# A change to a kernel

A Trainium2 kernel in raw Bass. Each change is traced through the code before it is run; then its result is given, and at the end why.

## The inputs

From the reference program:

~~~python
D_MODEL = 1024
BATCH = 1
SEQ = 1024
DEPTH = 1
DEC_BATCH = 1
DEC_SEQ = 64
PAST_LEN = 512
CHUNK = 64
CONV_W = 4
D_RNN = 1024
RG_BLOCKS = 8
RG_BW = D_RNN // RG_BLOCKS
RG_C = 8.0
D_ML = 2 * D_MODEL
H_ML = 8
DH_IN = D_ML // H_ML
DK = 128
DV = 256
D_FF = 4 * D_MODEL
EPS = 1e-6
IN_SIZES = (D_RNN, D_RNN, D_ML, D_ML, H_ML, H_ML, D_MODEL, D_MODEL)
D_IN_TOTAL = 2 * D_RNN + 2 * D_ML + 2 * H_ML + 2 * D_MODEL
kernel_name = 'hawk_mlstm_parallel_streaming_step'
~~~

The reference program's inputs, by name, type and shape:

~~~text
x_prompt: float32 [1, 1024, 1024]
x_sample: float32 [1, 64, 1024]
state_rglru_conv: float32 [1, 1, 3, 1024]
state_rglru_h: float32 [1, 1, 1024]
state_mlstm_conv: float32 [1, 1, 3, 2048]
state_mlstm_C: float32 [1, 1, 8, 256, 128]
state_mlstm_n: float32 [1, 1, 8, 128]
state_mlstm_m: float32 [1, 1, 8]
norm_mix: float32 [1, 1024]
w_in: float32 [1, 1024, 8208]
b_if: float32 [1, 16]
conv_rglru_w: float32 [1, 4, 1024]
conv_rglru_b: float32 [1, 1024]
rglru_wa: float32 [1, 8, 128, 128]
rglru_ba: float32 [1, 1024]
rglru_wx: float32 [1, 8, 128, 128]
rglru_bx: float32 [1, 1024]
rglru_lambda: float32 [1, 1024]
conv_mlstm_w: float32 [1, 4, 2048]
conv_mlstm_b: float32 [1, 2048]
mlstm_wq: float32 [1, 8, 256, 128]
mlstm_wk: float32 [1, 8, 256, 128]
mlstm_wv: float32 [1, 8, 256, 256]
w_branch_a: float32 [1, 1024, 1024]
w_branch_b: float32 [1, 2048, 1024]
w_out: float32 [1, 1024, 1024]
norm_mlp: float32 [1, 1024]
w_mlp_up: float32 [1, 1024, 4096]
w_mlp_down: float32 [1, 4096, 1024]
norm_final: float32 [1024]
~~~

## The kernel

This version passes the check below. Parts that the changes do not touch are left out, as marked.

~~~python
from contextlib import ExitStack
import numpy as np
import concourse.bass as bass
from concourse import mybir
F32 = mybir.dt.float32
F32R = mybir.dt.float32r
ACT = mybir.ActivationFunctionType
ALU = mybir.AluOpType
P = 128
D_MODEL = 1024
SEQ = 1024
DEC_SEQ = 64
# ... lines 13 to 22 left out
KB = D_MODEL // P
# ... lines 24 to 37 left out
CHUNK = 512
# ... lines 39 to 49 left out
W_GB = W_HEAD + PER_HEAD * LAST_HEAD + 2
GBS = KB - 1
W_OUT = W_GB + 2 * GBS
# ... lines 53 to 56 left out
D_PER_HEAD = 14
D_GB = D_HEAD + D_PER_HEAD * HEADS - 4
D_EARLY = D_GB
B_GROUPS = 2
B_UNITS = 4 * B_GROUPS
D_OUT = D_GB + 2 * KB
# ... lines 63 to 73 left out
A_GB, B_GB = A_HD + 4 * LAST_HEAD + 2, B_HD + 4 * LAST_HEAD + 2
A_WO, B_WO = A_GB + (GBS + 1) // 2, B_GB + GBS // 2
# ... lines 76 to 86 left out
FORMS = 7
B11, T1, T2, B21, T3, B22, T4 = range(FORMS)
P5, P6, P2, P7, P1, P3, P4 = range(1, FORMS + 1)
# ... lines 90 to 96 left out
QUARTERS = 7
# ... lines 98 to 118 left out
STORED = {B11: 0, T3: 1, B21: 2, B22: 3, T1: 4, T2: 5, T4: 6}
STORED_HI = {T1: 7, T4: 8}
KEPT = FORMS + len(SPLIT)
# ... lines 122 to 136 left out
XC, R, I, TH, G, SQ, H, GG = range(8)
IG, LF, EM, FF, MASK, MM, AR, EE = range(8)
ROWS_DVE, ROWS_ACT = 18, 7
FREE = 1
# ... lines 141 to 157 left out
def build(nc, x_t, small_d, rowmask_d, w_d, c0_d, rows_d, mixa_d, y_d, conv_d, hlast_d, c_d, n_d, m_d):
    outer = ExitStack()
    sb_in = lambda st, name, shape, dt=F32: st.enter_context(nc.sbuf_tensor(name, shape, dt))
    sb = lambda name, shape, dt=F32: sb_in(outer, name, shape, dt)
    sem = lambda name: outer.enter_context(nc.semaphore(name))
    ps = outer.enter_context(nc.psum_tensor("ps", [P, 8, BANK], F32))
    slot_a, slot_b = ps[:, 0:3, 0:TW], ps[:, 3:6, 0:TW]
    slots = [slot_a, slot_b]
    with ExitStack() as st:
        u_hi = sb_in(st, "u_hi", [P, KB, COLS], F32R)
        u_lo = sb_in(st, "u_lo", [P, KB, COLS], F32R)
    with ExitStack() as st:
        low = [[sb_in(st, f"form{f}_{part}", [P, 4, HALF], F32R) for part in ("hi", "lo")] for f in range(4)]
    with ExitStack() as st:
        last_x = sb_in(st, "last_x", [P, KB, 2, MC], F32R)
    with ExitStack() as st:
        b_low = [[sb_in(st, f"bform{f}_{part}", [P, 4, HB], F32R) for part in ("hi", "lo")] for f in range(4)]
    with ExitStack() as st:
# ... lines 176 to 178 left out
    w_raw = sb("w_raw", [P, 2, CHUNK])
    w_hi = sb("w_hi", [P, 2, CHUNK], F32R)
    w_lo = sb("w_lo", [P, 2, CHUNK], F32R)
    small = sb("small", [P, S_COLS])
# ... lines 183 to 188 stand in the diff
    hso = sb("hso", [P, KB, 2])
    nso = sb("nso", [P, HEADS, 2])
    mso = sb("mso", [HEADS, 2])
    less = sb("less", [P, KB])
    with ExitStack() as st:
        p0 = sb_in(st, "p0", [P, 4, COLS])
    with ExitStack() as st:
# ... lines 196 to 202 left out
        with ExitStack() as st2:
            rx_hi = sb_in(st2, "rx_hi", [P, COLS], F32R)
            rx_lo = sb_in(st2, "rx_lo", [P, COLS], F32R)
# ... lines 206 to 232 left out
    z_rows = acc[:, 0:2, :]
    with ExitStack() as st:
        b_high = [[sb_in(st, f"bform{f}_{part}", [P, 4, HB], F32R) for part in ("hi", "lo")] for f in range(4, 7)]
        b_rows = sb_in(st, "b_rows", [P, ROW_BUFS, COLS])
# ... lines 237 to 242 stand in the diff
        b_raw21 = sb_in(st, "b_raw21", [P, CHUNK])
# ... lines 244 to 249 stand in the diff
    with ExitStack() as st:
        act_hi = sb_in(st, "act_hi", [P, KB, COLS], F32R)
        act_lo = sb_in(st, "act_lo", [P, KB, COLS], F32R)
        tmp = sb_in(st, "tmp", [P, 4, COLS])
    with ExitStack() as st:
# ... lines 255 to 287 left out
    w_his = [w_hi[:, 0, :], w_hi[:, 1, :], hi2[:], hi3[:]]
    w_los = [w_lo[:, 0, :], w_lo[:, 1, :], lo2[:], lo3[:]]
# ... lines 290 to 292 left out
    res_t = [tmp[:, 0, 0:HALF]] * 3 + [tmp[:, 2, 0:HALF]]
    res_s = [tmp[:, 1, 0:HALF]] * 3 + [stage[:, 0, 0:HALF]]
    last_t3 = stage[:, 2, 0:HALF]
    squares = [tmp[:, 2, 0:MC]] * (KB - 1) + [stage[:, 1, 0:MC]]
# ... lines 297 to 304 stand in the diff
    kz = bc[:, 2, :]
    vt3 = vt[:].rearrange("p (c v) -> p c v", v=VW)
    conv1, conv2 = vt[:, 0:COLS], vt[:, COLS:2 * COLS]
    s_small, s_rowmask, s_raw0, s_raw1 = sem("small_in"), sem("rowmask_in"), sem("raw0_in"), sem("raw1_in")
# ... lines 309 to 311 left out
    s_chunk = sem("chunk_multiplied")
    s_drA, s_drB = sem("slot_a_drained"), sem("slot_b_drained")
    s_dr = [s_drA, s_drB]
# ... lines 315 to 318 left out
    s_sq, s_ssum, s_norm, s_std, s_rstd, s_nhi, s_nlo = [sem(n) for n in (
# ... lines 320 to 332 left out
    ao_st = [sem(f"mix_a_stored{j}") for j in range(2)]
# ... lines 334 to 346 left out
    g_sig, g_st = sem("gb_sigmoid"), sem("gb_stored")
# ... lines 348 to 355 left out
    r_raw22 = [sem(f"mlp_raw22_{j}") for j in range(2)]
    w_add, v_hi, v_lo = sem("weights_combined"), sem("weight_form_hi"), sem("weight_form_split")
    s_mm, s_snap, s_q = sem("product_done"), sem("partial_copied"), sem("quarter_out")
# ... lines 359 to 369 left out
    forms_d = nc.dram_tensor("hid_forms", (DOWN_GROUPS * KEPT, P, 4, HALF), F32, kind="Internal").ap()
# ... lines 371 to 396 left out
    def index(group, r, product):
        q = FORMS * 4 * group + FORMS * r + product
        if isinstance(group, int) and 4 * group + r == UNITS - 1 and product in (P3, P4):
            q -= 1
        return q
# ... lines 402 to 449 left out
    def last_raw_in(c):
        return [(r_raw11, 16 * UNITS + B_RAWS), (r_raw12, 16 * UNITS + B_RAWS), (r_raw21, 16 * UNITS + B_RAWS), (r_raw22[0], 8 * UNITS + B_RAWS // 2)][c % 4]
    def last_rstd(lo, hi, blocks):
        return rstd[:, lo:hi].rearrange("p (a c) -> p a c", a=1).broadcast_to([P, blocks, hi - lo])
    def b_index(t, product):
        q = FORMS * t + product
        if t == B_UNITS - 1 and product in (P3, P4):
            q -= 1
        return q
    def b_p1(t):
# ... lines 460 to 465 stand in the diff
        if k < 12:
            return b_rows[:, k % ROW_BUFS, :], h_in[k % ROW_BUFS], 16 * (k // ROW_BUFS) + 16
        return b_end_rows[:, k - 12, :], h_in[3], 64
    def loop(eng, n, body):
        with eng.Fori(0, n) as i:
            body(i)
    @block.sync
    def _(sp):
        sp.dma_start(w_raw[:, 0, :], w_d[0]).then_inc(s_raw[0], 16)
        sp.dma_start(small[:, S_GAIN:], small_d[:, S_GAIN:]).then_inc(s_x[0], 16)
        for j in range(KB):
# ... lines 477 to 479 left out
            elif j == 1:
# ... lines 481 to 487 left out
        def fetch(j, c, at):
            src = w_d[at:at + 1] if isinstance(at, int) else w_d[bass.ds(sp.snap(at), 1)]
            sp.wait_ge(s_wlo, j - 1)
            sp.dma_start(w_raw[:, c, :], src.rearrange("a p m -> p (a m)")).then_inc(s_raw[c], 16)
# ... lines 492 to 525 left out
        def raw(dst, n, inc):
            src = w_d[n:n + 1] if isinstance(n, int) else w_d[bass.ds(sp.snap(n), 1)]
            sp.dma_start(dst, src.rearrange("a p m -> p (a m)")).then_inc(inc, 16)
        def b_raw(dst, t, part, inc):
            group, r = divmod(t, 4)
            for first, end in ((0, 3), (3, 4)):
                at = D_HEAD + D_PER_HEAD * (4 * group + first) + (6 if 4 * group + first == LAST_HEAD else 10) + r
                src = w_d[at:at + D_PER_HEAD * (end - first - 1) + 1:D_PER_HEAD, :, part * P:(part + 1) * P]
                sp.dma_start(dst[:, first * P:end * P].rearrange("p (a m) -> p a m", m=P),
                             src.rearrange("a p m -> p a m")).then_inc(inc, 16)
        def b_load(f):
            sp.dma_start(b_form[f][1][:].bitcast(F32), y_forms_d[B_AT[f], :, 0:4, :]).then_inc(s_x[f + 1], 16)
        def b_row_load(k):
            dst, done, _ = b_row_buf(k)
            sp.dma_start(dst, (mixa_d if k % 2 else gbs_d)[k // 2]).then_inc(done, 16)
# ... lines 541 to 544 left out
        sp.wait_ge(s_chunk, W_GB)
# ... lines 546 to 548 left out
        b_load(T1)
        b_raw(b_raw21[:], 0, 2, r_raw21)
# ... lines 551 to 553 left out
        b_load(T2)
        gb_fetch(8, 10)
        sp.wait_ge(t_st, 16 * HEADS)
        b_raw(b_raw22[0][:], 0, 3, r_raw22[0])
# ... lines 558 to 561 left out
        sp.wait_ge(s_wlo, W_GB + 13)
        b_raw(raw11, 0, 0, r_raw11)
        sp.wait_ge(s_chunk, W_GB + 12)
        b_load(B21)
# ... lines 566 to 601 stand in the diff
        def late22_11(group, r):
            u, start = 4 * group + r, isinstance(group, int) and group == 0
            first, second = weights_at(group, r)
            if start and r == 0:
                sp.wait_ge(e_xy, 32 * 6)
                sp.wait_ge(e_zs, 32 * 3)
            else:
                sp.wait_ge(v_lo, FORMS * (u - 2) + P4 + 1 + B_PRODUCTS)
            raw(raw22s[r % 2], second + 1, r_raw22[r % 2])
            if start and r == 0:
                sp.wait_ge(s_wlo, W_MLP - 1)
            else:
                sp.wait_ge(w_add, 4 * u - 1 + B_ADDS)
            raw(raw11, first, r_raw11)
        def late21_12(group, r):
            u, start = 4 * group + r, isinstance(group, int) and group == 0
            first, second = weights_at(group, r)
            if not (start and r == 0):
                sp.wait_ge(v_lo, index(group, r, P7) - FORMS + 1 + B_PRODUCTS)
# ... lines 621 to 623 left out
            else:
                sp.wait_ge(w_add, 4 * u + B_ADDS)
# ... lines 626 to 633 left out
        def first_weights():
# ... lines 635 to 637 left out
            sp.wait_ge(s_chunk, W_MLP)
            late_forms(0)
            sp.wait_ge(w_add, 3 + B_ADDS)
# ... lines 641 to 645 left out
            sp.wait_ge(v_lo, index(0, 1, P7) - FORMS + 1 + B_PRODUCTS)
            raw(raw21, second, r_raw21)
            late_form(2, 1)
            sp.wait_ge(w_add, 4 + B_ADDS)
# ... lines 650 to 653 left out
        def up_weights(group):
            for r in range(4):
                u = 4 * group + r
                first = 32 * group + (D_MLP + 2 * r)
                sp.wait_ge(v_lo, index(group, r, P4) - 2 * FORMS + 1 + B_PRODUCTS)
                raw(raw22s[r % 2], first + 9, r_raw22[r % 2])
                sp.wait_ge(w_add, 4 * u - 1 + B_ADDS)
                raw(raw11, first, r_raw11)
                sp.wait_ge(v_lo, index(group, r, P7) - FORMS + 1 + B_PRODUCTS)
                raw(raw21, first + 8, r_raw21)
                sp.wait_ge(w_add, 4 * u + B_ADDS)
# ... lines 665 to 692 left out
        for c in range(2 * KB):
            if c < 2:
                sp.wait_ge(w_add, 4 * UNITS - 1 + c + B_ADDS)
            elif c < 4:
                sp.wait_ge(v_lo, index(ALL_GROUPS - 1, 3, P7) + 1 + B_PRODUCTS)
# ... lines 698 to 718 left out
    def _(pool):
# ... lines 720 to 723 left out
        def split(c, j, first):
            pool.wait_ge(s_raw[c], 16 * j + 16)
            if not first:
                pool.wait_ge(s_chunk, 2 * j + c - 1)
            nc.gpsimd.tensor_tensor(w_hi[:, c, :], w_raw[:, c, :], one, ALU.mult).then_inc(s_whi, 1)
# ... lines 729 to 738 left out
        pool.wait_ge(s_chunk, 2)
# ... lines 740 to 766 left out
            split(0, j + 4, False)
            split(1, j + 4, False)
        loop(pool, HEADS, head_chunks)
        for j in range(W_GB // 2 + 4, W_OUT // 2):
# ... lines 771 to 777 stand in the diff
            nc.gpsimd.tensor_tensor(out, x, y, op).then_inc(w_add, 1)
        def b_sum1(t):
            pool.wait_ge(r_raw21, 32 * t + 32)
            pool.wait_ge(r_raw22[t % 2], 32 * (t // 2) + 32)
            b_combine(b_sum[:], b_raw21[:], b_raw22[t % 2][:], ALU.add)
        def b_sum3(t):
            pool.wait_ge(r_raw11, 32 * t + 32)
            pool.wait_ge(w_add, 4 * t + 1)
            b_combine(b_raw21[:], raw11, b_raw21[:], ALU.subtract)
        def b_sum2(t):
            pool.wait_ge(v_lo, b_index(t, P5) + 1)
            b_combine(b_sum[:], b_sum[:], raw11, ALU.subtract)
        def b_sum4(t):
            pool.wait_ge(r_raw12, 32 * t + 32)
            pool.wait_ge(v_lo, b_index(t, P6) + 1)
            b_combine(b_sum[:], raw12, b_sum[:], ALU.subtract)
        def b_next(t):
            b_sum1(t)
            b_sum3(t)
            b_weight_lo(b_index(t, P5), b_sum[:])
            b_sum2(t)
            b_weight_lo(b_index(t, P6), b_sum[:])
            b_weight_lo(b_index(t, P2), raw12)
        b_weight_lo(0, raw11)
        b_next(0)
        for t in range(B_UNITS):
            final = t == B_UNITS - 1
            b_sum4(t)
            b_weight_lo(b_index(t, P7), b_raw21[:])
            if not final:
                b_weight_lo(b_p1(t + 1), raw11)
            b_weight_lo(b_index(t, P3), b_sum[:])
            b_weight_lo(b_index(t, P4), b_raw22[t % 2][:])
            if not final:
# ... lines 812 to 818 stand in the diff
            split(1, i + (W_OUT // 2 + 1), False)
        loop(pool, KB - 1, out_chunks)
        def lo(group, r, product, src):
            q, s = index(group, r, product), slot_of(group, r, product)
            pool.wait_ge(v_hi, q + 1 + B_PRODUCTS)
            nc.gpsimd.tensor_tensor(w_los[s], src, w_his[s].bitcast(F32), ALU.subtract).then_inc(v_lo, 1)
        def combine(out, a, b, op):
            nc.gpsimd.tensor_tensor(out, a, b, op).then_inc(w_add, 1)
        def sum1(group, r):
            u = 4 * group + r
            pool.wait_ge(r_raw21, 16 * u + 16 + B_RAWS)
            pool.wait_ge(r_raw22[r % 2], 32 * group + (16 * (r // 2) + 16) + B_RAWS // 2)
            combine(wsum[:], raw21, raw22s[r % 2], ALU.add)
        def sum3(group, r):
            pool.wait_ge(r_raw11, 16 * (4 * group + r) + 16 + B_RAWS)
            pool.wait_ge(w_add, 4 * (4 * group + r) + 1 + B_ADDS)
            combine(raw21, raw11, raw21, ALU.subtract)
        def sum2(group, r):
            pool.wait_ge(v_lo, index(group, r, P5) + 1 + B_PRODUCTS)
            combine(wsum[:], wsum[:], raw11, ALU.subtract)
        def sum4(group, r):
            pool.wait_ge(r_raw12, 16 * (4 * group + r) + 16 + B_RAWS)
            pool.wait_ge(v_lo, index(group, r, P6) + 1 + B_PRODUCTS)
            combine(wsum[:], raw12, wsum[:], ALU.subtract)
        def unit(group, r, final=False):
# ... lines 844 to 849 left out
            if not final:
                pool.wait_ge(v_lo, index(group, r, P3) + 1 + B_PRODUCTS)
# ... lines 852 to 859 left out
        def first_unit():
# ... lines 861 to 866 left out
            pool.wait_ge(v_lo, index(0, 0, P3) + 1 + B_PRODUCTS)
# ... lines 868 to 873 left out
        pool.wait_ge(v_hi, 1 + B_PRODUCTS)
        nc.gpsimd.tensor_tensor(w_los[0], raw11, w_his[0].bitcast(F32), ALU.subtract).then_inc(v_lo, 1)
# ... lines 876 to 878 left out
        pool.wait_ge(s_chunk, W_MLP)
# ... lines 880 to 904 left out
    def _(pe):
        def weight_block(slot, k, last_k, chunk, ws, off, last, rhs_hi, rhs_lo, before=None, done=None, parts=None):
            if chunk is not None:
                pe.wait_ge(s_wlo, chunk + 1)
            if before is not None:
                before(k)
            hi, lo = (w[:, off:off + P] for w in parts or (w_hi[:, ws, :], w_lo[:, ws, :]))
            terms = list(enumerate(((hi, rhs_hi), (hi, rhs_lo), (lo, rhs_hi))))
            order = [(n, t) for n in range(3) for t in range(TILES)]
            for n, t in order:
                w, r = terms[n][1]
                mm = nc.tensor.matmul(slots[slot][:, t, :], w, r(k)[:, t * TW:(t + 1) * TW],
                                      start=(k == 0 and n == 0), stop=(k == last_k and n == 2))
            if last:
                mm.then_inc(s_chunk, 1)
            elif k == last_k and done is not None:
                mm.then_inc(done, 1)
        def product(slot, blocks, rhs_hi, rhs_lo, before=None, done=None):
            for k, (chunk, ws, off, last) in enumerate(blocks):
                weight_block(slot, k, len(blocks) - 1, chunk, ws, off, last, rhs_hi, rhs_lo, before, done)
        def full(chunk):
            return [(chunk + k // 4 if k % 4 == 0 else None, k // 4, (k % 4) * P, k % 4 == 3) for k in range(KB)]
# ... lines 927 to 945 left out
        def first_block():
# ... lines 947 to 949 left out
            for n, (w, x) in enumerate(((hi, u_hi), (lo, u_hi), (hi, u_lo))):
                if n == 2:
                    pe.wait_ge(s_nlo, 1)
# ... lines 953 to 955 left out
        def first_xr(k):
            pe.wait_ge(s_nlo, k + 1)
# ... lines 958 to 1005 left out
        def ao(i):
            for half in range(2):
                pe.wait_ge(s_dr[half], (A_AO, B_AO)[half] + i)
                product(half, full(W_WPA + 4 * i + 2 * half), lambda k: ya_hi[:, k, :], lambda k: ya_lo[:, k, :],
                        before=lambda k: pe.wait_ge(r_ylo, k + 1 + FREE))
# ... lines 1011 to 1026 left out
        def head(h, final=False):
# ... lines 1028 to 1030 left out
            product(0, [(c0, 0, 0, False), (None, 0, P, False)], *C,
                    before=lambda k: pe.wait_ge(m_clo, 2 * h + k + 1), done=s_k_mm)
# ... lines 1033 to 1059 left out
            mm.then_inc(s_chunk, 1)
# ... lines 1061 to 1101 left out
        loop(pe, LAST_HEAD, head)
        head(LAST_HEAD, True)
        for i in range(GBS - 2):
            pe.wait_ge(s_dr[i % 2], (A_GB, B_GB)[i % 2] + i // 2)
            product(i % 2, full(W_GB + 2 * i), *U)
        for c in range(4):
            i = GBS - 2 + c % 2
            if c < 2:
                pe.wait_ge(s_dr[i % 2], (A_GB, B_GB)[i % 2] + i // 2)
            for k in range(4):
# ... lines 1112 to 1118 stand in the diff
                    pe.wait_ge(b_flo, b_lo_at(group, f, k // 2))
                w_h, w_l = (w[:, k * P:(k + 1) * P] for w in (b_his[s], b_los[s]))
                for n, (l, x) in enumerate(((w_h, b_form[f][0]), (w_h, b_form[f][1]), (w_l, b_form[f][0]))):
                    for lo, hi in HBT:
                        mm = nc.tensor.matmul(out[:, lo:hi], l, x[:, k, lo:hi],
                                              start=(k == 0 and n == 0), stop=(k == 3 and n == 2))
            mm.then_inc(s_mm, 1)
        b_multiply(0, B11, 0)
        pe.wait_ge(s_drA, A_WO)
        for t in range(B_UNITS):
            group, final = t // 4, t == B_UNITS - 1
            if t:
                pe.wait_ge(s_q, QUARTERS * t - 2)
            b_multiply(b_index(t, P5), T1, group)
            if t:
                pe.wait_ge(s_snap, t + 1)
            else:
                pe.wait_ge(s_drB, B_WO)
            b_multiply(b_index(t, P6), T2, group)
            if t:
                pe.wait_ge(s_q, QUARTERS * t - 1)
            b_multiply(b_index(t, P2), B21, group)
            if t:
                pe.wait_ge(s_q, QUARTERS * t)
            else:
                pe.wait_ge(s_snap, 1)
            b_multiply(b_index(t, P7), T3, group)
            pe.wait_ge(s_q, QUARTERS * t + 2)
            if not final:
                b_multiply(b_p1(t + 1), B11, (t + 1) // 4)
            b_multiply(b_index(t, P3), B22, group)
            pe.wait_ge(s_q, QUARTERS * t + 3)
# ... lines 1151 to 1161 stand in the diff
            for k in range(4):
                if ready is not None:
                    for made, count in ready(f, k):
                        pe.wait_ge(made, count)
# ... lines 1166 to 1170 left out
            mm.then_inc(s_mm, 1)
        def mean_square(group, r):
            b = 2 * slot_of(group, r, P4)
# ... lines 1174 to 1181 left out
        def unit(group, r, ready, ready_next, final=False):
            u = 4 * group + r
            start = isinstance(group, int) and group == 0
            if not (start and r == 0):
                pe.wait_ge(s_q, QUARTERS * u - 2 + B_QUARTERS)
            multiply(group, r, P5, ready)
            if not (start and r == 0):
                pe.wait_ge(s_snap, u + 1 + B_UNITS)
            multiply(group, r, P6, ready)
            if not (start and r == 0):
                pe.wait_ge(s_q, QUARTERS * u - 1 + B_QUARTERS)
            multiply(group, r, P2, ready)
            if start and r == 0:
                pe.wait_ge(s_snap, 1 + B_UNITS)
            else:
                pe.wait_ge(s_q, QUARTERS * u + B_QUARTERS)
            multiply(group, r, P7, ready)
            pe.wait_ge(s_q, QUARTERS * u + 2 + B_QUARTERS)
            if not final:
                multiply(group, r, P1, ready_next)
            if start and r in (1, 2):
                pe.wait_ge(s_q, QUARTERS * u + 3 + B_QUARTERS)
                mean_square(group, r)
            multiply(group, r, P3, ready)
            pe.wait_ge(s_q, QUARTERS * u + 3 + B_QUARTERS)
# ... lines 1207 to 1224 left out
        pe.wait_ge(v_lo, 1 + B_PRODUCTS)
        for k in range(4):
            pe.wait_ge(s_nlo, LO_AT[0, B11, k])
# ... lines 1228 to 1232 left out
        mm.then_inc(s_mm, 1)
# ... lines 1234 to 1254 left out
        for n in range(LAST_BANKS):
            if n % 2 == 0:
                pe.wait_ge(s_q, QUARTERS * (UNITS - 1) + (3, 5)[n // 2] + B_QUARTERS)
# ... lines 1258 to 1268 left out
        for k in range(0, KB, 2):
            pe.wait_ge(s_nlo, LO_LAST + k + 2)
# ... lines 1271 to 1294 left out
    def _(act):
        def a(out, in_, f, inc, **kw):
            nc.scalar.activation(out, in_, f, **kw).then_inc(inc, 1)
# ... lines 1298 to 1317 left out
        act.wait_ge(s_chunk, W_RG + 3)
        nc.scalar.activation(as3(rpre[:, TAIL:]), slots[RG_SLOT[0][XR]], ACT.Copy).then_inc(s_dr[RG_SLOT[0][XR]], 1)
# ... lines 1320 to 1328 left out
        def gates_out(n, half):
            wa, wx = RG_SLOT[half][WA], RG_SLOT[half][WX]
            act.wait_ge(s_r_mm, n + 1)
            nc.scalar.activation(as3(acc[:, R, :]), slots[wa], ACT.Sigmoid, bias=rp[:, 5:6]).then_inc(s_dr[wa], 1)
            act.wait_ge(s_chunk, W_RG + 7 * n + 7)
            nc.scalar.activation(as3(acc[:, I, :]), slots[wx], ACT.Sigmoid, bias=rp[:, 6:7]).then_inc(s_dr[wx], 1)
# ... lines 1335 to 1341 left out
        def rg(i, half, last):
# ... lines 1343 to 1356 left out
            if last:
                act.wait_ge(s_chunk, W_EARLY + 2)
                nc.scalar.activation(as3(rpre[:, 0:COLS]), slot_a, ACT.Copy).then_inc(s_drA, 1)
# ... lines 1360 to 1387 left out
        def ga_load(n, half):
            src = mixa_d[n:n + 1] if isinstance(n, int) else mixa_d[bass.ds(n, 1)]
            act.dma_start(ga[:, half, :], src.rearrange("a p c -> p (a c)")).then_inc(ga_in[half], 16)
        act.wait_ge(ga_st, 16 * KB)
        act.wait_ge(s_chunk, W_EARLY)
        for half in range(2):
            ga_load(half, half)
        def ao(i, half, last=False):
# ... lines 1396 to 1399 left out
            act.wait_ge(s_dr[half], (A_AO, B_AO)[half] + i + 1)
            act.dma_start(dst, ga[:, half, :]).then_inc(ao_st[half], 16)
            if not last:
                act.wait_ge(ao_st[half], 16 * i + 16)
# ... lines 1404 to 1435 left out
        def load_head(h):
            one = bass.ds(h, 1)
            src = rows_d[one].rearrange("a r c -> a (r c)")
            act.dma_start(bc[:, 0:2, :].rearrange("p r c -> p (r c)"),
                          src[:, 0:2 * COLS].broadcast_to([P, 2 * COLS])).then_inc(m_bc, 16)
            act.dma_start(csm[:, 0:DV], c0_d[one].rearrange("a p v -> p (a v)")).then_inc(m_c0, 16)
        act.wait_ge(s_chunk, W_X0 + 2)
        act.wait_ge(w_st, 48)
        for half in range(2):
            act.wait_ge(ao_st[half], 16 * KB // 2)
# ... lines 1446 to 1450 left out
        def head(h, last):
            c0 = W_HEAD + PER_HEAD * h
            em_row = rows_d[bass.ds(h, 1)].rearrange("a r c -> a (r c)")[:, 2 * COLS:]
            for cb in range(2):
                act.wait_ge(s_dr[cb], (A_HD, B_HD)[cb] + 4 * h)
                a(z_rows[:, cb, :], z_rows[:, cb, :], ACT.Sigmoid, m_zs)
            act.wait_ge(s_k_mm, h + 1)
            nc.scalar.activation(as3(kz), slot_a, ACT.Copy).then_inc(s_drA, 1)
            act.wait_ge(s_chunk, c0 + 1)
# ... lines 1460 to 1474 left out
            nc.scalar.activation(vt3[:, 0:6, 0:DV], some_v(0, 6), ACT.Copy).then_inc(s_drA, 1)
            act.wait_ge(s_va, 2 * h + 2)
            nc.scalar.activation(vt3[:, 6:7, 0:DV], some_v(3, 1), ACT.Copy).then_inc(m_vt6, 1)
            act.wait_ge(s_chunk, c0 + 2)
            nc.scalar.activation(vt3[:, 7:NCH, 0:DV], some_v(4, NCH - 7), ACT.Copy).then_inc(s_drB, 1)
# ... lines 1480 to 1506 left out
        loop(act, LAST_HEAD, lambda h: head(h, False))
        head(LAST_HEAD, True)
        def gate_store(n, row, count):
            a(acc[:, row, :], acc[:, row, :], ACT.Sigmoid, g_sig)
            act.wait_ge(g_sig, count)
            act.dma_start(gbs_d[n], acc[:, row, :]).then_inc(g_st, 16)
        def gb_out(i):
            act.wait_ge(s_dr[i % 2], (A_GB, B_GB)[i % 2] + i // 2 + 1)
            gate_store(i + 1, GB_ROW[i], i + 2)
        def b_form_hi(g, f):
            act.wait_ge(s_x[f + 1], 16 * g + 32)
            for half in range(2):
                hi, lo = (part[:, 2 * half:2 * half + 2, :] for part in b_form[f])
                a(hi, lo.bitcast(F32), ACT.Copy, b_fhi)
        def b_load(f):
            act.dma_start(b_form[f][1][:].bitcast(F32), y_forms_d[B_AT[f], :, 4:8, :]).then_inc(s_x[f + 1], 16)
# ... lines 1523 to 1529 stand in the diff
        gb_out(1)
        b_form_hi(0, B11)
        gb_out(2)
        b_form_hi(0, T1)
        gb_out(3)
        b_form_hi(0, T2)
# ... lines 1536 to 1540 left out
        act.wait_ge(w_add, 1)
        act.wait_ge(s_chunk, W_GB + 13)
        b_weight_hi(b_index(0, P5), b_sum[:])
        gb_out(5)
        b_form_hi(0, B21)
        act.wait_ge(w_add, 3)
        act.wait_ge(s_chunk, W_GB + 14)
# ... lines 1548 to 1552 left out
        def b_copy1(t):
            act.wait_ge(s_mm, b_p1(t) + 1)
            if t > 4:
                act.wait_ge(b_acc, 4 * (t - 5) + 2)
            elif t:
                act.wait_ge(s_q, QUARTERS * (t - 1) + 3)
            a(b_snap1[:], b_pairs[b_slot(b_p1(t))], ACT.Copy, s_snap)
        def mix_hi(n):
            act.wait_ge(f_row, 2 * n + 2)
            a(act_hi[:, n, :], acc[:, n, :], ACT.Copy, s_nhi)
        def b_step(t, step):
            if (t, step) == (0, 1):
                b_form_hi(0, B22)
            elif (t, step) == (0, 2):
                b_form_hi(0, T4)
            elif (t, step) == (2, 5):
                act.wait_ge(y_st, 32 * HEADS)
                act.wait_ge(t_st, 16 * HEADS)
                b_load(B11)
            elif t == 3 and step in (1, 2, 3):
                if step == 1:
# ... lines 1574 to 1597 stand in the diff
            final = t == B_UNITS - 1
            act.wait_ge(w_add, 4 * t + 2)
            b_weight_hi(b_index(t, P7), b_raw21[:])
            b_step(t, 0)
# ... lines 1602 to 1605 left out
            act.wait_ge(w_add, 4 * t + 4)
            b_weight_hi(b_index(t, P3), b_sum[:])
            b_step(t, 2)
            act.wait_ge(r_raw22[t % 2], 32 * (t // 2) + 32)
            b_weight_hi(b_index(t, P4), b_raw22[t % 2][:])
            b_step(t, 3)
            if not final:
                act.wait_ge(w_add, 4 * t + 5)
# ... lines 1614 to 1616 left out
                act.wait_ge(w_add, 4 * t + 7)
# ... lines 1618 to 1624 left out
        act.wait_ge(s_nlo, KB + KB)
        for half in range(2):
# ... lines 1627 to 1629 left out
        def w_form(group, r, product, src):
            q, s = index(group, r, product), slot_of(group, r, product)
            act.wait_ge(s_mm, q - WSLOTS + 1 + B_PRODUCTS)
# ... lines 1633 to 1637 left out
        def late_store(f, part, j, src, inc):
            act.dma_start(late_d[late_at(f, part) + j], src).then_inc(inc, 16)
        def upper(j):
            p, n = 2 * j, j
            act.wait_ge(s_dr[0], A_WO + j + 1)
# ... lines 1643 to 1652 left out
        def lower_hi(j):
            n = 4 + j
            act.wait_ge(s_dr[1], B_WO + j + 1)
# ... lines 1656 to 1658 left out
        def lower(j):
# ... lines 1660 to 1669 left out
            act.wait_ge(s_nlo, LO_AT[0, T2, j])
# ... lines 1671 to 1691 left out
        act.wait_ge(s_chunk, W_MLP - 1)
        a(w_his[0], raw11, ACT.Copy, v_hi)
        act.wait_ge(w_add, 1 + B_ADDS)
        act.wait_ge(s_chunk, W_MLP)
        a(w_his[1], wsum[:], ACT.Copy, v_hi)
        lower_hi(3)
        act.wait_ge(w_add, 3 + B_ADDS)
# ... lines 1699 to 1704 left out
        act.wait_ge(w_add, 2 + B_ADDS)
# ... lines 1706 to 1708 left out
        act.wait_ge(s_mm, 1 + B_PRODUCTS)
# ... lines 1710 to 1716 left out
        def store(group, r):
            act.wait_ge(h_step, STEPS * (4 * group + r) + STEPS)
            for src, first, n in ((hid_q[r % 2], 0, 4), (hid_t[r % 2], 4, 3), (hid_h[r % 2], 7, 2)):
                dst = forms_d[bass.ds(KEPT * group + first, n)][:, :, r, :]
                act.dma_start(dst.rearrange("f p c -> p f c"), src).then_inc(h_st[r % 2], 16)
# ... lines 1722 to 1727 left out
        def relu2(group, r, i):
            u, ap = 4 * group + r, hid_out(group, r)[(0, 3)[i]]
            act.wait_ge(s_q, QUARTERS * u + (3, 4)[i] + B_QUARTERS)
# ... lines 1731 to 1747 left out
        def load_split(v, f):
# ... lines 1749 to 1751 left out
            for part in range(2):
                src = forms_d[KEPT * (v - 1) + (STORED[f] if part else STORED_HI[f])]
                act.dma_start(form[f][part][:].bitcast(F32), src).then_inc(done, 16)
# ... lines 1755 to 1771 left out
        def last_weight(c):
            if c in (0, 1, 6):
                act.wait_ge(s_mm, index(ALL_GROUPS - 1, 3, {0: P2, 1: P7, 6: P3}[c]) + 1 + B_PRODUCTS)
            elif c == 10:
                act.wait_ge(s_mm, PRODUCTS + B_PRODUCTS)
# ... lines 1777 to 1782 left out
        def free1(group, r):
# ... lines 1784 to 1786 left out
            else:
                act.wait_ge(s_q, QUARTERS * u + 3 + B_QUARTERS)
        def unit(group, r, between=None, final=False):
            u, n = 4 * group + r, following(group, r)
            between = between if between is not None else (lambda step: None)
            act.wait_ge(w_add, 4 * u + 2 + B_ADDS)
# ... lines 1793 to 1798 left out
            act.wait_ge(w_add, 4 * u + 4 + B_ADDS)
            w_form(group, r, P3, wsum[:])
            between(2)
            act.wait_ge(r_raw22[r % 2], 32 * group + (16 * (r // 2) + 16) + B_RAWS // 2)
            w_form(group, r, P4, raw22s[r % 2])
            between(3)
            if not final:
                act.wait_ge(w_add, 4 * u + 5 + B_ADDS)
                w_form(*n, P5, wsum[:])
                between(4)
                act.wait_ge(s_mm, index(group, r, P1) + 1 + B_PRODUCTS)
                free1(group, r)
                copy1(u + 1, bank(group, r, P1))
                act.wait_ge(w_add, 4 * u + 7 + B_ADDS)
# ... lines 1813 to 1821 left out
        act.wait_ge(w_add, 4 + B_ADDS)
        w_form(0, 0, P3, wsum[:])
        act.wait_ge(r_raw22[0], 16 + B_RAWS // 2)
# ... lines 1825 to 1953 left out
    def _(dve):
# ... lines 1955 to 2003 left out
        for k, step in enumerate(steps[1:]):
# ... lines 2005 to 2132 left out
        dve.wait_ge(s_chunk, W_GATES + 2)
# ... lines 2134 to 2146 left out
        def ao(i, half):
            n = 2 * i + half
            dve.wait_ge(ao_sig, n + 1)
            dve.wait_ge(s_chunk, W_WPA + 2 * n + 2)
# ... lines 2151 to 2164 left out
        def xm(h, chunk, drained, between=lambda step: None, first=False):
            V.tensor_copy(bp[:].rearrange("p a b -> p (a b)"), small[:, bass.ds(16 * h + S_ML, 16)])\
                .then_inc(m_bp, 1)
            def xm_out(cb):
                dve.wait_ge(s_chunk, chunk + 2 * cb + 2)
# ... lines 2170 to 2172 left out
            for cb in range(2):
                other = between if cb else (lambda step: None)
                dve.wait_ge(s_dr[cb], drained[cb])
# ... lines 2176 to 2205 left out
        def z_out(h, chunk):
            for cb in range(2):
                dve.wait_ge(s_chunk, chunk + 2 * cb + 2)
# ... lines 2209 to 2294 left out
        def gb_out(i):
            dve.wait_ge(s_chunk, W_GB + 2 * i + 2 + (i == GBS - 2))
# ... lines 2297 to 2319 left out
        def b_quarter(t, product, out, part, count):
            q = b_index(t, product)
            dve.wait_ge(s_mm, q + 1)
            dve.wait_ge(s_q, QUARTERS * t + count)
            tt(out, b_pairs[b_slot(q)], part, ALU.add, s_q)
        def b_added(t, part, n, half, count, done):
            dve.wait_ge(s_q, QUARTERS * t + count)
# ... lines 2327 to 2332 left out
                if k:
                    dve.wait_ge(f_row, k)
                tt(acc[:, n, :], acc[:, n, :], buf, (ALU.mult, ALU.add)[k % 2], f_row)
        def mix_lo(n):
# ... lines 2337 to 2345 stand in the diff
                mix_row(2 * (t - 5) + 1)
        s1, s2 = b_snap1[:], b_snap2[:]
        for t in range(B_UNITS):
            n0, n1 = 2 * (t % 4), 2 * (t % 4) + 1
            b_quarter_part = (b_index(t, P6), b_index(t, P5))
            dve.wait_ge(s_mm, b_quarter_part[0] + 1)
            dve.wait_ge(s_snap, t + 1)
            if t:
                dve.wait_ge(s_q, QUARTERS * t)
            tt(s2, b_pairs[b_slot(b_quarter_part[0])], s1, ALU.add, s_q)
            dve.wait_ge(s_mm, b_quarter_part[1] + 1)
            dve.wait_ge(s_q, QUARTERS * t + 1)
            tt(b_snap4, b_pairs[b_slot(b_quarter_part[1])], s2, ALU.add, s_q)
            b_step(t, 1)
            if t < 4:
                if t == 0:
                    dve.wait_ge(g_st, 16 * KB)
# ... lines 2363 to 2398 left out
        def lo_scaled(f, j, src, n):
            dve.wait_ge(s_nhi, HI_AT[0, f, j])
            stt(form[f][1][:, j, :], src, gain2(n), form[f][0][:, j, :].bitcast(F32), ALU.mult, ALU.subtract, s_nlo)
        def lo_plain(f, j, src):
            dve.wait_ge(s_nhi, HI_AT[0, f, j])
            tt(form[f][1][:, j, :], src, form[f][0][:, j, :].bitcast(F32), ALU.subtract, s_nlo)
# ... lines 2405 to 2408 left out
        def res_ssum(p):
            dve.wait_ge(s_sq, KB + p + 1)
            tt(tmp[:, 3, 0:MC], tmp[:, 3, 0:MC], squares[p], ALU.add, s_ssum)
# ... lines 2412 to 2418 stand in the diff
            V.tensor_tensor(two(acc[:, n, 0:whole]), slots[half][:, 0:2, :], two(tmp[:, half, 0:whole]), ALU.add)
            V.tensor_tensor(acc[:, n, whole:SEQ], slots[half][:, 2, 0:SEQ - whole], tmp[:, half, whole:SEQ], ALU.add)
            tt(acc[:, n, SEQ:MC], slots[half][:, 2, SAMPLE0 - whole:TW], tmp[:, half, SAMPLE0:COLS], ALU.add, s_dr[half])
            dve.wait_ge(s_dr[half], (A_WO, B_WO)[half] + p // 2 + 1)
        def upper(j):
# ... lines 2424 to 2428 left out
            lo_scaled(B11, j, acc[:, n, FIRST], n)
            dve.wait_ge(o_e, 4 * j + 1)
            lo_plain(T1, j, scratch)
# ... lines 2432 to 2468 left out
        def mm_done(group, r, product):
            dve.wait_ge(s_mm, index(group, r, product) + 1 + B_PRODUCTS)
        def partials(group, r):
            u = 4 * group + r
            mm_done(group, r, P6)
            dve.wait_ge(s_snap, u + 1 + B_UNITS)
            tt(as2(snap2[:]), bank(group, r, P6), as2(snap1[:]), ALU.add, s_q)
            mm_done(group, r, P5)
            dve.wait_ge(s_q, QUARTERS * u + 1 + B_QUARTERS)
            tt(as2(snap4), bank(group, r, P5), as2(snap2[:]), ALU.add, s_q)
        def quarter(group, r, product, out, part, count):
            mm_done(group, r, product)
            dve.wait_ge(s_q, QUARTERS * (4 * group + r) + count + B_QUARTERS)
# ... lines 2482 to 2484 left out
        def relu2(group, r, i):
            u, ap = 4 * group + r, hid_out(group, r)[(1, 2)[i]]
            dve.wait_ge(s_q, QUARTERS * u + (6, 7)[i] + B_QUARTERS)
# ... lines 2488 to 2517 left out
        def up_unit(group, r, prev, extra=None):
# ... lines 2519 to 2522 left out
            dve.wait_ge(s_q, QUARTERS * (4 * group + r) + B_QUARTERS)
# ... lines 2524 to 2580 left out
        for r in range(4):
# ... lines 2582 to 2587 left out
            dve.wait_ge(s_q, QUARTERS * u + B_QUARTERS)
# ... lines 2589 to 2606 left out
        def direct(group, r, product, n, half, part, count, over):
            mm_done(group, r, product)
            dve.wait_ge(s_q, QUARTERS * (4 * group + r) + max(count, over) + B_QUARTERS)
            tt(as2(acc[:, n, (FIRST, SECOND)[half]]), bank(group, r, product), as2(part), ALU.add, s_q)
        def mixed(u, part, half, n, count, done):
            dve.wait_ge(s_q, QUARTERS * u + count + B_QUARTERS)
# ... lines 2613 to 2618 left out
        for r in range(4):
            u = 4 * group + r
            dve.wait_ge(s_q, QUARTERS * u + B_QUARTERS)
# ... lines 2622 to 2640 left out
        for group in range(UP_GROUPS + 1, ALL_GROUPS):
            for r in range(4):
                u, part1, part2 = 4 * group + r, snap1[:], snap2[:]
                final = (group, r) == (ALL_GROUPS - 1, 3)
                dve.wait_ge(s_q, QUARTERS * u + B_QUARTERS)
# ... lines 2646 to 2727 left out
def kernel(**inputs):
# ... lines 2729 to 2807 left out
    made = {k: nc.dram_tensor("out_" + k, s, F32, kind=kind).ap() for k, s, kind in (
# ... lines 2809 to 2829 left out
~~~

## The check

Each version is built for the chip and then run in the instruction-level simulator with its race detector on. The run must end, and the outputs must be finite and agree with the reference within bounds. A version can fail by a data race, a semaphore race, a deadlock, NaN or inf, wrong values, a read of memory that it has not written, or a refusal by the build. The simulator fills memory that was never written with NaN and refuses most reads of bytes that still belong to an earlier tile.

## Change 1, to the kernel above

~~~diff
--- before.py
+++ after.py
@@ -183,6 +183,9 @@
     ones = sb("ones", [P, P])
     eps_c = sb("eps_c", [P, 1])
     warm = sb("warm", [P, 1])
+    with ExitStack() as st:
+        b_hi4 = sb_in(st, "b_hi4", [P, CHUNK], F32R)
+        b_lo4 = sb_in(st, "b_lo4", [P, CHUNK], F32R)
     rstd2 = sb("rstd2", [P, COLS])
     rstd = rstd2[:, 0:COLS]
     cso = sb("cso", [P, 24, 6])
@@ -237,6 +240,8 @@
         b_hi3 = sb_in(st, "b_hi3", [P, CHUNK], F32R)
         b_lo3 = sb_in(st, "b_lo3", [P, CHUNK], F32R)
         sb_in(st, "gap9", [P, COLS - 2 * CHUNK])
+        with ExitStack() as st2:
+            b_lo5 = sb_in(st2, "b_lo5", [P, CHUNK], F32R)
         b_sum = sb_in(st, "b_sum", [P, CHUNK])
         b_hi2 = sb_in(st, "b_hi2", [P, CHUNK], F32R)
         b_lo2 = sb_in(st, "b_lo2", [P, CHUNK], F32R)
@@ -244,6 +249,8 @@
         sb_in(st, "gap10", [P, 2 * COLS - 4 * CHUNK])
         with ExitStack() as st2:
             t_sums = sb_in(st2, "t_sums", [P, 4, HB])
+        with ExitStack() as st2:
+            b_hi5 = sb_in(st2, "b_hi5", [P, CHUNK], F32R)
         b_raw22 = [sb_in(st, f"b_raw22_{j}", [P, CHUNK]) for j in range(2)]
         b_snap1 = sb_in(st, "b_snap1", [P, HB])
         b_snap2 = sb_in(st, "b_snap2", [P, HB])
@@ -297,8 +304,8 @@
     def as2(ap):
         return ap.rearrange("p (a b) -> p a b", a=2)
     b_form = {B11: b_high[0], T1: b_high[1], T2: b_high[2], B21: b_low[0], B22: b_low[1], T3: b_low[2], T4: b_low[3]}
-    b_his = [w_hi[:, 0, :], w_hi[:, 1, :], b_hi2[:], b_hi3[:]]
-    b_los = [w_lo[:, 0, :], w_lo[:, 1, :], b_lo2[:], b_lo3[:]]
+    b_his = [w_hi[:, 0, :], w_hi[:, 1, :], b_hi2[:], b_hi3[:], b_hi4[:], b_hi5[:]]
+    b_los = [w_lo[:, 0, :], w_lo[:, 1, :], b_lo2[:], b_lo3[:], b_lo4[:], b_lo5[:]]
     b_pairs = [ps[:].rearrange("p a b -> p (a b)")[:, 1024 * j + 238:1024 * j + 238 + HB] for j in range(4)]
     b_snap4 = small[:, 0:HB]
     y_quarters = z_rows.rearrange("p a (b c) -> p (a b) c", b=2)
@@ -460,6 +467,9 @@
         return b_index(t - 1, P1) if t else 0
     def b_slot(q):
         return (q + 3) % 4
+    def b_weights(q):
+        last = (b_index(B_UNITS - 1, P7), b_index(B_UNITS - 1, P3))
+        return 4 + last.index(q) if q in last else b_slot(q)
     def b_lo_at(g, f, half):
         return 2 * (FORMS * g + B_ORDER.index(f)) + half + 1
     def b_row_buf(k):
@@ -566,36 +576,44 @@
         b_load(T3)
         sp.wait_ge(s_wlo, W_GB + 14)
         b_raw(raw12, 0, 1, r_raw12)
+        b_raw(b_raw22[1][:], 1, 3, r_raw22[1])
         sp.wait_ge(s_chunk, W_GB + 14)
         b_load(B22)
         b_load(T4)
-        sp.wait_ge(g_st, 16 * KB)
-        b_row_load(0)
-        sp.wait_ge(ao_st[0], 16 * KB // 2)
-        sp.wait_ge(ao_st[1], 16 * KB // 2)
-        b_row_load(1)
-        b_row_load(2)
         for t in range(1, B_UNITS + 1):
             if t < B_UNITS:
                 if t > 1:
                     sp.wait_ge(v_lo, b_index(t - 2, P4) + 1)
-                b_raw(b_raw22[t % 2][:], t, 3, r_raw22[t % 2])
+                    b_raw(b_raw22[t % 2][:], t, 3, r_raw22[t % 2])
                 sp.wait_ge(w_add, 4 * t - 1)
                 b_raw(raw11, t, 0, r_raw11)
                 sp.wait_ge(v_lo, b_index(t - 1, P7) + 1)
                 b_raw(b_raw21[:], t, 2, r_raw21)
                 sp.wait_ge(w_add, 4 * t)
                 b_raw(raw12, t, 1, r_raw12)
+            if t == 1:
+                sp.wait_ge(g_st, 16 * KB)
+                b_row_load(0)
+                sp.wait_ge(ao_st[0], 16 * KB // 2)
+                sp.wait_ge(ao_st[1], 16 * KB // 2)
+                b_row_load(1)
+                b_row_load(2)
             if t > 5:
                 n = t - 6
                 for k in range(4 * n + 3, min(4 * n + 7, 12)):
                     sp.wait_ge(f_row, k - 2)
                     b_row_load(k)
+        sp.wait_ge(w_add, 4 * B_UNITS - 1)
+        fetch(W_OUT, 0, D_OUT)
+        sp.wait_ge(w_add, 4 * B_UNITS)
+        sp.wait_ge(v_lo, b_index(B_UNITS - 1, P2) + 1)
+        fetch(W_OUT + 1, 1, D_OUT + KB)
         sp.wait_ge(s_mm, b_index(B_UNITS - 1, P2) + 1)
         for k in range(12, 16):
             b_row_load(k)
-        sp.wait_ge(w_add, 4 * B_UNITS)
-        with sp.Fori(0, KB // 2) as j:
+        fetch(W_OUT + 2, 0, D_OUT + 1)
+        fetch(W_OUT + 3, 1, D_OUT + KB + 1)
+        with sp.Fori(1, KB // 2) as j:
             for n in range(2):
                 for q in range(2):
                     fetch(4 * j + (W_OUT + 2 * n + q), q, 2 * j + (D_OUT + KB * n + q))
@@ -771,7 +789,7 @@
             split(0, j, False)
             split(1, j, False)
         def b_weight_lo(q, src):
-            s = b_slot(q)
+            s = b_weights(q)
             pool.wait_ge(v_hi, q + 1)
             nc.gpsimd.tensor_tensor(b_los[s], src, b_his[s].bitcast(F32), ALU.subtract).then_inc(v_lo, 1)
         def b_combine(out, x, y, op):
@@ -812,7 +830,7 @@
                 pool.wait_ge(v_lo, b_index(t, P3) + 1)
                 b_next(t + 1)
         for c in range(2):
-            pool.wait_ge(s_mm, b_index(B_UNITS - 1, (P7, P3)[c]) + 1)
+            pool.wait_ge(s_mm, (b_index(B_UNITS - 2, P4), b_index(B_UNITS - 1, P5))[c] + 1)
             split(c, W_OUT // 2, False)
         def out_chunks(i):
             split(0, i + (W_OUT // 2 + 1), False)
@@ -1112,7 +1130,7 @@
                 weight_block(i % 2, 4 * (c // 2) + k, KB - 1, W_GB + 2 * (GBS - 2) + c if k == 0 else None, c % 2, k * P,
                              k == 3, *U)
         def b_multiply(q, f, group):
-            s, out = b_slot(q), b_pairs[b_slot(q)]
+            s, out = b_weights(q), b_pairs[b_slot(q)]
             pe.wait_ge(v_lo, q + 1)
             for k in range(4):
                 if k % 2 == 0:
@@ -1151,11 +1169,19 @@
             b_multiply(b_index(t, P4), T4, group)
         A = (lambda k: act_hi[:, k, :], lambda k: act_lo[:, k, :])
         pe.wait_ge(s_q, QUARTERS * B_UNITS - 1)
-        def wo(i):
+        for c in range(4):
+            half = c % 2
+            if c < 2:
+                pe.wait_ge(s_dr[half], (A_WO, B_WO)[half])
+            if c == 1:
+                pe.wait_ge(s_q, QUARTERS * B_UNITS)
+            for k in range(4):
+                weight_block(half, 4 * (c // 2) + k, KB - 1, W_OUT + c if k == 0 else None, half, k * P, k == 3, *A,
+                             before=lambda k: pe.wait_ge(s_nlo, KB + k + 1))
+        with pe.Fori(1, KB // 2) as i:
             for half in range(2):
                 pe.wait_ge(s_dr[half], (A_WO, B_WO)[half] + i)
-                product(half, full(W_OUT + 4 * i + 2 * half), *A, before=lambda k: pe.wait_ge(s_nlo, KB + k + 1))
-        loop(pe, KB // 2, wo)
+                product(half, full(W_OUT + 4 * i + 2 * half), *A)
         def multiply(group, r, product, ready):
             s, f, out = slot_of(group, r, product), OPERAND[product], bank(group, r, product)
             pe.wait_ge(v_lo, index(group, r, product) + 1 + B_PRODUCTS)
@@ -1523,7 +1549,7 @@
         def b_weight_hi(q, src):
             if q >= 4:
                 act.wait_ge(s_mm, q - 3)
-            a(b_his[b_slot(q)], src, ACT.Copy, v_hi)
+            a(b_his[b_weights(q)], src, ACT.Copy, v_hi)
         act.wait_ge(g_u, 1)
         gate_store(0, EARLY_ROW, 1)
         gb_out(0)
@@ -1574,24 +1600,24 @@
                     b_form_hi(1, B11)
                 act.wait_ge(s_mm, b_index(3, (P5, P6, P2)[step - 1]) + 1)
                 b_load((T1, T2, B21)[step - 1])
+                if step == 3:
+                    b_form_hi(1, T1)
             elif (t, step) == (3, 4):
                 act.wait_ge(s_mm, b_index(3, P7) + 1)
                 b_load(T3)
-                b_form_hi(1, T1)
+                b_form_hi(1, T2)
             elif (t, step) == (3, 5):
-                b_form_hi(1, T2)
+                b_form_hi(1, B21)
             elif (t, step) == (3, 6):
                 act.wait_ge(s_mm, b_index(3, P3) + 1)
                 b_load(B22)
-                b_form_hi(1, B21)
+                b_form_hi(1, T3)
             elif (t, step) == (4, 0):
                 act.wait_ge(s_mm, b_index(3, P4) + 1)
                 b_load(T4)
             elif (t, step) == (4, 1):
-                b_form_hi(1, T3)
+                b_form_hi(1, B22)
             elif (t, step) == (4, 2):
-                b_form_hi(1, B22)
-            elif (t, step) == (4, 3):
                 b_form_hi(1, T4)
         b_copy1(0)
         for t in range(B_UNITS):
@@ -2337,9 +2363,9 @@
             dve.wait_ge(s_nhi, KB + n + 1)
             tt(act_lo[:, n, :], acc[:, n, :], act_hi[:, n, :].bitcast(F32), ALU.subtract, s_nlo)
         def b_step(t, step):
-            f = {(0, 1): B22, (0, 2): T4, (3, 1): B11, (3, 3): T1, (3, 4): T2, (3, 5): B21,
-                 (4, 1): T3, (4, 2): B22, (4, 3): T4}.get((t, step))
-            if f is not None:
+            made = {(0, 1): (B22,), (0, 2): (T4,), (3, 1): (B11,), (3, 3): (T1, T2), (3, 4): (B21,), (3, 5): (T3,),
+                    (4, 1): (B22,), (4, 2): (T4,)}
+            for f in made.get((t, step), ()):
                 b_form_lo(int(t > 0), f)
             if t >= 5 and step == 1:
                 mix_row(2 * (t - 5))
@@ -2412,7 +2438,7 @@
             dve.wait_ge(s_ssum, KB - 1 + p + 1)
         def res_out(p):
             n, half = ROWS[p], p % 2
-            dve.wait_ge(s_chunk, W_OUT + 2 * p + 2)
+            dve.wait_ge(s_chunk, W_OUT + 2 * p + 2 + (p == 0))
             dve.wait_ge(g_in[half], 16 * (p // 2) + 16)
             whole = 2 * TW
             two = lambda ap: ap.rearrange("p (a b) -> p a b", a=2)
~~~

### Trace

1. The hunks in order.
 - `b_hi4`/`b_lo4` are placed over `rstd2`, `b_lo5` over `b_sum`, and `b_hi5` over `b_raw22[0]`. `b_his`/`b_los` get six entries.
 - `b_weights(q)` sends the last unit's P7 and P3 to weight slots 4 and 5; PSUM keeps `b_slot`.
 - SP loads `b_raw22[1]` earlier and rows 0 to 2 later, and hoists and reorders four W_OUT fetches.
 - Pool uses `b_weights`, and its two splits wait on earlier products.
 - PE uses `b_weights`. The first output pair runs as four interleaved chunks, with a loop from 1.
 - ACT uses `b_weights` and makes the group 1 high forms earlier.
 - DVE regroups its low forms, and `res_out(0)` waits for one more chunk.

2. Product numbers. Unit 7 has P5=50, P6=51, P2=52, P7=53, P3=54, P4=55; unit 6 ends with P1=47, P3=48, P4=49. `b_slot` gives 49→0, 50→1, 51→2, 52→3, 53→0, 54→1, 55→2. With 53 and 54 moved, the last users of `w_hi/w_lo` slots 0 and 1 are 49 and 50.

3. Does Pool's first output split overwrite weights still in use? It waits for `b_index(6,P4)+1`=50 and `b_index(7,P5)+1`=51 on `s_mm`, exactly the ends of products 49 and 50. `split` also waits for `s_chunk` W_OUT-1 and W_OUT, reached by the gate products. All six `b_weight_hi`, `b_weight_lo` and `b_multiply` weight choices go through `b_weights`, so no party keeps the old slot. It closes.

4. Is `b_lo5` safe over `b_sum`? Both are CHUNK wide at one address. Pool computes `b_sum - b_hi5` into it for q=54, elementwise in place. ACT's read of `b_sum` is complete by `v_hi` ≥ 55. After it the final unit has no `b_next`, so `b_sum` is not written again, and P4 reads `b_raw22[1]`. PE reads after `v_lo` ≥ 55.

5. Is `b_hi5` safe over `b_raw22[0]`? Unit 7 uses index 1. Index 0 last serves unit 6, whose P4 low subtraction is `v_lo` 50. ACT's write for q=54 waits `s_mm` ≥ 51; PE only ran product 50 after `v_lo` ≥ 51, so the reader is finished. The loads stop at t=7, so no DMA lands on index 0 later.

6. Is `b_hi4/b_lo4` safe over `rstd2`? Two chunks are 1024 columns. The existing `gap9` width `COLS - 2 * CHUNK` needs COLS of at least 1024, so both fit inside `rstd2`. The first normalisation lies far before, and the next rstd is computed from residual rows that DVE reads only after output chunks, which PE issues after product 53. Other uses of `rstd2` are in left-out lines; no printed line uses it in this phase.

7. What follows in memory? `act_hi`, `act_lo`, `tmp` restart at the base of this region. `b_hi2` stays in use until product 55 and lies next to `b_sum`, so a `tmp` load needed product 55 finished already; the new PE reads are of 53 and 54. The lines of those loads are left out. `squares` in the `b_raw22` part follow output chunks.

8. The SP change. Unit 1's `b_raw22[1]` is loaded after `s_wlo` W_GB+14, and `t_st` ≥ 16*HEADS was waited for before `b_raw22[0]`, so `t_sums` is free. Its 32 increments are the first on `r_raw22[1]`, matching `32*(1//2)+32`. For t=2 and up the load stays under its `v_lo` wait. Row 0 still stands behind the `g_st` wait, and rows 1 and 2 behind it and both `ao_st` waits; all are needed only from unit 5's mixing. The unit 1 raw loads no longer follow those waits, but write buffers unit 0 already loaded.

9. Do the hoisted fetches overwrite live raw weights? The adds of unit 7 count sum1=29, sum3=30, sum2=31, sum4=32. `raw11` is last read by sum2, so `4*B_UNITS - 1`=31 frees slot 0. `raw12` is read by P2 forms and sum4; `w_add` 32 and `v_lo` 53 free slot 1. The third fetch waits for `s_wlo` W_OUT+1, given by Pool's split, which needs only fetched data and product 49. No cycle appears.

10. Order of weights. The old first trip used D_OUT, D_OUT+1 for half 0 and D_OUT+KB, D_OUT+KB+1 for half 1. The new chunks 0..3 hold D_OUT, D_OUT+KB, D_OUT+1, D_OUT+KB+1; PE takes half 0 k 0-3, half 1 k 0-3, half 0 k 4-7, half 1 k 4-7, with raw and weight slot equal to half. They match. SP then does 3 trips of 4, giving 16; Pool splits 2 + 14 = 16; PE 4 + 12 = 16.

11. PSUM. Slot a is banks 0-2 and slot b is banks 3-5. Product 53 is in banks 0-1, 54 in 2-3, 55 in 4-5. The waits of the PE unit loop map `s_q` 7t+5 to P7, 7t+6 to P3, 7t+7 to P4. So 55 frees slot a, and chunk 1 waits for 56 before touching banks 4-5. By the Trainium skill's PSUM page, `first_mm` clears only the banks and quadrants that it writes; the two open groups are in different banks, so interleaving them keeps both sums.

12. Does DVE read an incomplete result? Half 0 ends with chunk 2, `s_chunk` W_OUT+3; `res_out(0)` waits `W_OUT+0+2+1`. Half 1 ends at W_OUT+4, and p=1 waits W_OUT+4. p=2 waits W_OUT+6, the unchanged order. The activation waits dropped from trips 1-3 were met in trip 0: chunk 2 and 3 wait up to KB+8 on `s_nlo`.

13. Form orders. DVE's low order is B11, T1, T2, B21, T3, B22, T4 before and after, as `b_lo_at` counts. ACT makes highs in the same order. Each follows its load: T1 loaded at step 1 and made at 3, T2 2→4, B21 3→5, T3 4→6, B22 (3,6)→(4,1), T4 (4,0)→(4,2).

14. Could DVE step (3,3) deadlock, needing T2's high form from ACT (3,4)? ACT there waits for product P7 of unit 3, which PE runs after `s_q` 21 and old group 0 forms, all behind DVE already. Previously DVE (3,3) wanted T1, made at ACT (3,4): the same partner. (3,4) pairs with ACT (3,5), (3,5) with (3,6), (4,1) and (4,2) with themselves, again the former partners. ACT's new calls wait only on DMAs. No cycle.

15. Weighing. All counts agree and each alias has an ordering line, apart from users of `rstd2` and `tmp` loads in left-out lines. The riskiest access is ACT's write of `b_hi5` over `b_raw22[0]`, closed by `act.wait_ge(s_mm, q - 3)` with q=54. The forecast is a pass.

Verdict before the run: it passes the check (chance of passing: 83 in 100).

### Result

The version passed the check. It also gave the right result on a Trainium2 chip.

## Why change 1 passed

A near version failed with a data race:

~~~text
PsumBankConflict: PSUM bank conflict (core 0): PE WRITE(ps) and the earlier DVE READ(ps) both use PSUM bank 4, partitions 0-31, and nothing orders them: the earlier instruction is DVE instruction #984 and engine PE is only synchronized with DVE instructions through #978.
Prior Instruction I-16081 : DVE TensorTensor wait:S[quarter_out]>=54 out=[dt.float32@b_snap2_set:[[546, 128], [1, 546]]] in=[dt.float32@ps_set+2286:[[4096, 128], [1, 546]], dt.float32@b_snap2_set:[[546, 128], [1, 546]]] op=AluOpType.add  update:S[quarter_out]++1
[cut]
~~~

From that version to this one:

~~~diff
--- before.py
+++ after.py
@@ -1174,4 +1174,6 @@
             if c < 2:
                 pe.wait_ge(s_dr[half], (A_WO, B_WO)[half])
+            if c == 1:
+                pe.wait_ge(s_q, QUARTERS * B_UNITS)
             for k in range(4):
                 weight_block(half, 4 * (c // 2) + k, KB - 1, W_OUT + c if k == 0 else None, half, k * P, k == 3, *A,
~~~

The easiest place to break is PE's first output pair. `b_slot(55)` is 2, so unit 7's P4 product starts at column 1024*2+238 = 2286 of `ps` and covers banks 4 and 5. `slot_b` is `ps[:, 3:6, 0:TW]`, banks 3 to 5, and chunk 1 starts writing it.

The wait before the loop, `QUARTERS * B_UNITS - 1` = 55, covers DVE's reads of P7 in banks 0-1 and of P3 in banks 2-3. That is enough for `slot_a`. DVE's read of P4 gives the 56th increment, and `if c == 1: pe.wait_ge(s_q, QUARTERS * B_UNITS)` waits for it.

The near version lacks only those two lines. Its message names DVE #984 reading `ps_set+2286` in bank 4, while PE is synchronized only through #978. The `>=54` in the message is what the DVE instruction waits for, not the count it produces. Likely the PE write is chunk 1's first one into bank 4, since the message gives no PE instruction id.

The deciding rule is that a PE write needs to be ordered, here by a wait, after another engine's earlier read of the same bank and quadrant. It comes from the message and the Trainium skill's PSUM page, which guards by bank × quadrant. The alias `b_hi5` over `b_raw22[0]` holds by `act.wait_ge(s_mm, q - 3)`, 51 for q=54.

The trace in hindsight. The forecast was right. Step 11 decided it: it put product 55 in banks 4-5, let 55 free `slot_a`, and required 56 before chunk 1. The near version's message confirms that need.

Step 3 is false in "All six": three functions choose a weight slot, with five indexings of `b_his` or `b_los`. Step 9 is false in "needs only fetched data and product 49": the split also waits on `s_chunk`, and stands on Pool behind the low form of q=55, whose high form waits for `s_mm` 52. Step 8 is too wide in "write buffers unit 0 already loaded": that holds for `raw11`, `b_raw21` and `raw12`, but unit 0 loads only `b_raw22[0]`, so the moved load of `b_raw22[1]` rests on the `t_st` wait that the step names earlier.

Steps 6 and 7 rested on left-out users of `rstd2` and left-out `tmp` loads; step 9 also assumed where `raw11` and `raw12` lie. The pass settles these for the simulator's check, and the chip run gave the right result.

To carry over. When a product loop over two PSUM slots is interleaved or started earlier, map each slot's banks to the last reads of the previous phase, and check that each slot's first write waits for the count given by the last of those reads, not for the count that frees the other slot.
